# A change to a kernel

A Trainium2 kernel in raw Bass. Each change is traced through the code before it is run; then its result is given, and at the end why.

## The inputs

From the reference program:

~~~python
D_MODEL = 1024
BATCH = 1
SEQ = 256
DEPTH = 2
HEAD_DIM = 64
N_SB_HEADS = 12
SB_WIDTH = N_SB_HEADS * HEAD_DIM
N_MEM_HEADS = 4
MEM_WIDTH = N_MEM_HEADS * HEAD_DIM
MEM_TOKENS = 256
MIX_WIDTH = SB_WIDTH + MEM_WIDTH
POOL_WINDOWS = (2, 4, 8, 16)
N_POOL_GROUPS = len(POOL_WINDOWS)
POOL_WIDTH = SB_WIDTH
POOL_GROUP = POOL_WIDTH // N_POOL_GROUPS
D_FF = -(-8 * D_MODEL // (3 * 256)) * 256
SB_BLOCK = 128
N_A_LAYERS = DEPTH // 2
N_B_LAYERS = DEPTH - N_A_LAYERS
EPS = 1e-6
DEPTH_2 = 1
N_HEADS_A = 8
N_IDX_HEADS = 8
IDX_DIM = 32
TOPK_TOKENS = 256
N_HEADS_B = 8
N_KV_GROUPS_B = 2
HEADS_PER_GROUP = N_HEADS_B // N_KV_GROUPS_B
CMP_BLOCK = 32
CMP_STRIDE = 16
CMP_HIDDEN = 128
SLC_BLOCK = 64
N_SLC_BLOCKS = 16
WINDOW = 512
FORCED_SCORE = 1.0e4
N_BUCKETS = 32
MAX_DISTANCE = 128
D_FF_2 = 4 * D_MODEL
Q_BLOCK_A = 128
Q_BLOCK_B = 64
W_QA = N_HEADS_A * HEAD_DIM
W_KA = HEAD_DIM
W_VA = HEAD_DIM
W_QI = N_IDX_HEADS * IDX_DIM
W_KI = IDX_DIM
W_WI = N_IDX_HEADS
def setup_inputs(seed=0):
    out = dict(first_inputs(seed))
    for name, value in second_inputs(seed + 1).items():
        if name != "x":
            out[name + "_2"] = value
    return out
def setup_inputs(seed=0):
    import zlib
    import numpy as np
    out = dict(_drawn_inputs(seed))
    spreads = {}
    factors = {'mem_norm': 8.0,
     'kv_norm': 2.841,
     'b_norm_mix': 4.897,
     'norm_mix_2': 3.283,
     'cmp_pe_k_2': 8.0,
     'cmp_pe_v_2': 3.078,
     'norm_mlp_2': 3.141,
     'norm_final_2': 2.727}
    for name, (base, spread) in spreads.items():
        noise = np.random.default_rng([zlib.crc32(name.encode()), seed]).standard_normal(out[name].shape)
        drawn = base * np.exp(spread * noise) if base else spread * noise
        out[name] = __import__('jax').numpy.asarray(drawn.astype(out[name].dtype))
    for name, factor in factors.items():
        out[name] = (out[name] * factor).astype(out[name].dtype)
    return out
~~~

## The kernel

This version passes the check below. Parts that the changes do not touch are left out, as marked.

~~~python
from contextlib import ExitStack
import numpy as np
import concourse.bass as bass
from concourse import mybir
S = 256
D = 1024
P = 128
KC = D // P
FF1 = 2816
FF2 = 4096
SB = 768
HD = 64
# ... lines 13 to 16 left out
NEG = -1.0e30
TAKEN = -3.0e38
TABLE_J0 = 255
C_QA, C_KA, C_VA, C_QI, C_KI, C_WI, C_QB, C_KVB, C_GB = 0, 512, 576, 640, 896, 928, 936, 1448, 2216
C_KC, C_VC, C_KS, C_VS, C_KW, C_VW = (C_KVB + 128 * n for n in range(6))
# ... lines 22 to 26 left out
U0, G0, EMPTIED_BY, PAIR = {}, {}, [], []
_u = 0
for _n, _c, _g, _e in JOBS:
    U0[_n], G0[_n] = _u, len(EMPTIED_BY)
# ... lines 31 to 34 left out
def emptied(g, engine):
    return EMPTIED_BY[:g + 1].count(engine)
# ... lines 37 to 44 left out
A0 = {"mem_a": 0, "mem_b": 4, "nsa": 8, "dsa": 24}
O0 = {"mem_a": 0, "sb": 2, "mem_b": 8, "nsa": 10, "dsa": 14}
def build(nc, A):
    fp32, f32r, i32 = mybir.dt.float32, mybir.dt.float32r, mybir.dt.int32
    ACT, ALU, AX = mybir.ActivationFunctionType, mybir.AluOpType, mybir.AxisListType
    ctx = ExitStack()
    with ctx:
        def sem(name):
            return ctx.enter_context(nc.semaphore(name))
        first = (nc.sbuf_base + 31) // 32 * 32
        plan = {"at": 0}
        def place(name, cols, dt=fp32, at=None):
            if at is None:
                at = plan["at"]
                plan["at"] += cols
            return nc.alloc_sbuf_tensor_at(name, [P, cols], dt, offset=first + 4 * at)
        w_lo = place("w_lo", NRAW * UNIT, f32r)
        raw = place("raw", NRAW * UNIT, at=0)
        w_hi = place("w_hi", NRAW * UNIT, f32r)
        x_sb = place("x_sb", 2 * D)
        a_hi = place("a_hi", KC * S, f32r)
        a_lo = place("a_lo", KC * S, f32r)
# ... lines 67 to 72 stand in the diff
        h_hi = place("h_hi", 32 * S, f32r)
        h_lo = place("h_lo", 32 * S, f32r)
        r2 = plan["at"]
        xn = place("xn", 2 * D)
        kvm = place("kvm", 2 * 2 * 512)
        work_b = plan["at"]
# ... lines 79 to 85 stand in the diff
        pct = place("pct", 512)
        cw = place("cw", 706)
        gates = place("gates", 2 * 2 * D, at=r2)
        mlp_a = place("mlp_a", 2 * 1024, at=r2)
        mlp_b = place("mlp_b", 2 * 1024, at=work_b)
        gfin = place("gfin", D, at=work_b)
        assert first + 4 * plan["at"] <= nc.sbuf_usable_end, (first + 4 * plan["at"], nc.sbuf_usable_end)
        cur = {"at": r1}
        def over(name, cols):
            t = place(name, cols, at=cur["at"])
            cur["at"] += cols
            assert cur["at"] <= r2, name
            return t
# ... lines 99 to 105 left out
        stage = over("stage", 512 + 16)
# ... lines 107 to 111 left out
        qB = over("qB", 2 * D)
        qTB = over("qTB", 8 * S)
        kTB = over("kTB", 6 * S)
        mkTB = over("mkTB", 512)
        sbE = over("sbE", 2 * 384)
        sbL = over("sbL", 2 * 384)
        sbW = over("sbW", 2 * 384)
        cur["at"] = r1
# ... lines 120 to 125 stand in the diff
        s_hi, s_lo, s_mm = sem("hi_split"), sem("lo_split"), sem("unit_multiplied")
        s_gact, s_gdve = sem("groups_emptied_act"), sem("groups_emptied_dve")
        s_x, s_mem, s_cst, s_pin, s_out = (sem(n) for n in ("x_loaded", "mem_loaded", "consts_loaded",
                                                                  "pool_loaded", "out_stored"))
        s_tabp, s_tab, s_tabd, s_strip = sem("table_product"), sem("table_copied"), sem("table_stored"), sem("strips_loaded")
        s_gamT, s_gam = sem("gamma_transposed"), sem("gamma_copied")
        s_ssq, s_rst, s_half, s_sig = sem("squares_summed"), sem("rms_inverted"), sem("half_multiplied"), sem("gates_ready")
        s_tp, s_nhi, s_nlo = sem("normed_transposed"), sem("normed_hi"), sem("normed_lo")
        s_dve, s_act = sem("dve_chain"), sem("act_chain")
        s_gfin, s_tin, s_sbc = sem("final_gamma_loaded"), sem("table_inputs_loaded"), sem("sb_consts_loaded")
        s_pool, s_poolc, s_grp = sem("pooled"), sem("pooled_copied"), sem("grouped")
        s_ghi, s_glo = sem("grouped_hi"), sem("grouped_lo")
        s_qk, s_qkc = sem("qk_transposed"), sem("qk_copied")
        s_lg, s_m, s_e, s_p = sem("logits"), sem("row_max"), sem("exps"), sem("probs")
        s_pt, s_ptc, s_pv = sem("probs_transposed"), sem("probsT_copied"), sem("values_mixed")
        s_ohi, s_olo = sem("pair_hi"), sem("pair_lo")
        s_z, s_sbe, s_sbl, s_tri, s_arg, s_wt, s_sbpv = (sem(n) for n in ("sb_scores", "sb_log1p", "sb_softplus",
            "sb_summed", "sb_exponent", "sb_weights", "sb_mixed"))
        s_sg, s_hb, s_ht, s_hhi, s_hlo = (sem(n) for n in ("gate_act", "hidden", "hidden_transposed",
                                                         "hidden_hi", "hidden_lo"))
        s_x2p, s_x2h, s_x2, s_gel, s_cmpp, s_cmpc = (sem(n) for n in ("cmp_tokens", "cmp_hi", "cmp_lo",
            "cmp_gelu", "cmp_kv", "cmp_kv_copied"))
        s_uarg, s_tanh = sem("gelu_arg"), sem("gelu_tanh")
        s_clg, s_clm, s_cex, s_cp, s_cpt, s_cptc = (sem(n) for n in ("cmp_logits", "cmp_shifted", "cmp_exps",
            "cmp_probs", "cmp_probsT", "cmp_probsT_copied"))
# ... lines 151 to 156 stand in the diff
        s_peT, s_pec, s_x2t = sem("embeddings_transposed"), sem("embeddings_copied"), sem("cmp_tokens_transposed")
        def tok(t, cols, T):
            return t[:, T * cols:(T + 1) * cols]
        def ch(t, c, n=1):
# ... lines 161 to 163 left out
        def bank(b, lo=0, hi=512):
            return ps[:, b, lo:hi]
        def pair_banks(q, lo=0, hi=512):
# ... lines 167 to 173 left out
        nmax = [tiny[:, 16 + 2 * n:18 + 2 * n] for n in range(2)]
        rsum = [tiny[:, 20 + 2 * n:22 + 2 * n] for n in range(2)]
        rrec = [tiny[:, 24 + 2 * n:26 + 2 * n] for n in range(2)]
        cmx, csum, crec = (tiny[:, 32 + 16 * n:48 + 16 * n] for n in range(3))
        gb = tiny[:, 80:128]
        wi = tiny[:, 128:144]
        top8 = tiny[:, 144:160]
# ... lines 181 to 192 left out
        def _(sp):
            sp.dma_start(ident[:, :], A["ident"]).then_inc(s_cst, 16)
            sp.dma_start(gamrow[0:NGROW, :], A["gamma_rows"]).then_inc(s_cst, 16)
# ... lines 196 to 238 left out
        def _(pool):
# ... lines 240 to 248 left out
            for n, kv in enumerate(("k", "v")):
                pool.dma_start(per[16 * n:16 * n + 16, :], A[f"cmp_pe_{kv}_2"].rearrange("(j r) d -> j (r d)", r=2))\
                    .then_inc(s_ind, 16)
                pool.dma_start(w2[:, HD * n:HD * n + HD], A[f"cmp_w2_{kv}_2"]).then_inc(s_ind, 16)
            pool.wait_ge(s_mm, U0["down2"] + 1)
            pool.dma_start(gfin[:, :], A["norm_final_2"].partition_broadcast(P)).then_inc(s_gfin, 16)
        @block.scalar
        def _(act):
            A_ = nc.scalar.activation
            chain = [0]
            def link(ins):
                chain[0] += 1
                ins.then_inc(s_act, 1)
                act.wait_ge(s_act, chain[0])
            def split_hi(us, i=0, n=UNIT):
                act.wait_ge(s_raw[us % NRAW], 16 * (us // NRAW + 1) + 16 * i)
                if not (isinstance(i, int) and us + 4 * i < NRAW):
                    act.wait_ge(s_mm, 4 * i + us - NRAW + 1)
                A_(ring(w_hi, us)[:, 0:n], ring(raw, us)[:, 0:n], ACT.Copy).then_inc(s_hi, 1)
# ... lines 268 to 276 left out
            def transposed_hi(k, dsts, banks):
                for r in banks:
                    act.wait_ge(s_tp, 4 * k + r + 1)
                    for j in range(2):
                        for g, hi in dsts:
                            c = 2 * r + j
                            src = bank(4 + r, S * j, S * j + S)
                            if g is None:
                                ins = A_(ch(hi, c), src, ACT.Copy)
                            else:
                                ins = A_(ch(hi, c), src, ACT.Copy, scale=gam[:, g + c:g + c + 1])
                    ins.then_inc(s_nhi, 1)
            def enter_norm(norm, prev, set_, dsts, following):
                split_hi(U0[following])
                split_hi(U0[following] + 1)
                transposed_hi(SET[set_], dsts, (0, 1))
                act.wait_ge(s_gdve, emptied(G0[prev], "dve"))
                squares(norm, x_sb, 0)
# ... lines 295 to 313 stand in the diff
                        a = a0 + i - 1
                        act.wait_ge(s_pt, a + 1)
                        if a >= 2:
                            act.wait_ge(s_pv, a - 1)
                        wd = units[i - 1]["w"][1][1]
# ... lines 319 to 330 stand in the diff
            def presplit(name):
                for j in range(2):
                    split_hi(U0[name] + j)
# ... lines 334 to 336 left out
            def empty_group(g, view, norm, func=ACT.Copy, hi=512):
# ... lines 338 to 340 left out
                ins.then_inc(s_gact, 1)
# ... lines 342 to 359 left out
            def empty_wide(name, dst, units, norm, then):
                act.wait_ge(s_mm, U0[name] + units)
# ... lines 362 to 370 left out
            act.wait_ge(s_mm, U0["mem_a"] + 2)
            empty_group(G0["mem_a"], both(kvm[:, 0:1024], 512, 0), "mem")
            for r in range(4):
                act.wait_ge(s_pool, r + 1)
                A_(poolT[0:96, 512 * r:512 * r + 512], ps[0:96, 4 + r, :], ACT.Copy).then_inc(s_poolc, 1)
            act.wait_ge(s_mm, U0["mem_b"] + 2)
            empty_group(G0["mem_b"], both(kvm[:, 1024:2048], 512, 0), "mem")
            presplit("a_out")
            for c in range(6):
                act.wait_ge(s_grp, c + 1)
                g = 8 * len(GAMMAS) + c
                A_(ch(m_hi, c), bank(c % 4, 0, S), ACT.Copy, scale=gam[:, g:g + 1]).then_inc(s_ghi, 1)
            def q_copy(k, dst, b, scale):
                act.wait_ge(s_qk, k + 1)
                A_(dst, bank(b), ACT.Copy, scale=scale).then_inc(s_qkc, 1)
            act.wait_ge(s_tabp, 1)
# ... lines 387 to 393 stand in the diff
                def body(bs, i, last=False, final=False):
                    b_of = bs + 2 * i
                    if not last:
                        for q in range(1 if final else 2):
                            split_hi(U0[name] + 2 * bs + 2 + q, i)
                        act.wait_ge(s_mm, U0[name] + 2 * bs + 2 + 4 * i)
                        if not isinstance(b_of, int) or b_of >= 2:
                            act.wait_ge(s_gdve, emptied(G0[name] - 1, "dve") + b_of - 1)
                        for T in range(2):
                            g0 = 1024 * (bs % 2) + 256 * T
                            ins = A_(mlp_a[:, g0:g0 + 256], bank(2 * PAIR[G0[name] + bs] + T, 0, 256), ACT.Sigmoid,
                                     scale=rst[norm][:, T:T + 1])
# ... lines 406 to 408 left out
                    if last or not isinstance(b_of, int) or b_of >= 1:
                        b = bs - 1
                        act.wait_ge(s_ht, done + b + 1 + 2 * i)
                        A_(h_hi[:, bass.ds(512 * b + 1024 * i, 512)], bank(4 + b % 2), ACT.Copy).then_inc(s_hhi, 1)
# ... lines 413 to 427 left out
            for b in range(3):
# ... lines 429 to 431 left out
                act.wait_ge(s_mm, U0["kv"] + 2 * b + 2)
# ... lines 433 to 440 left out
            for i in range(NSB + 3):
                if i < NSB:
# ... lines 443 to 446 left out
                    link(A_(e, bank(L0 + i % 4, 0, 384), ACT.Abs))
                    link(A_(e, e, ACT.Exp, scale=-1.0))
                    A_(e, e, ACT.Ln, bias=1.0).then_inc(s_sbe, 1)
                if 1 <= i <= NSB:
                    act.wait_ge(s_arg, i)
                    w = sbW[:, 384 * ((i - 1) % 2):384 * ((i - 1) % 2) + 384]
# ... lines 453 to 459 stand in the diff
            gated_act("b_gu", 11, "b_ffn")
            rest("b_down", 11)
            enter_norm("final1", "b_down", "mix2", [(GCOL["norm_mix_2"], a_hi)], "front")
# ... lines 463 to 467 left out
            for b in range(5):
                us = U0["front"] + 2 * b + 2
# ... lines 470 to 477 left out
                act.wait_ge(s_mm, min(us, U0["cmp"]))
                n = 512 if b < 4 else 192
                empty_group(G0["front"] + b, both(front, W_FRONT, 512 * b, n), "front", hi=n)
            act.wait_ge(s_gact, emptied(G0["front_rest"], "act"))
            A_(gb.rearrange("p (t n) -> p t n", t=2), both(front, W_FRONT, C_GB, 24), ACT.Sigmoid).then_inc(s_gb, 1)
            act.preload_act_table(ACT.Exp)
            act.wait_ge(s_peT, 1)
            A_(peT, bank(6, 0, 32), ACT.Copy).then_inc(s_pec, 1)
            act.wait_ge(s_x2p, 1)
            A_(x2h, pb[:, 0:960], ACT.Copy).then_inc(s_x2h, 1)
# ... lines 488 to 490 left out
            def index_relu(h):
# ... lines 492 to 494 left out
                A_(pt[:, 512 * (h % 2):512 * (h % 2) + 512], bank(L0 + h % 2), ACT.Relu).then_inc(s_rl, 1)
# ... lines 496 to 498 left out
            A_(gth, ga2, ACT.Tanh).then_inc(s_tanh, 1)
# ... lines 500 to 503 left out
            A_(vcmp, bank(7, 0, 128), ACT.Copy).then_inc(s_cmpc, 1)
            for h in range(4, 8):
                index_relu(h)
            def gate_block(b):
                act.wait_ge(s_mm, U0["gates"] + 2 * b + 2)
                empty_group(G0["gates"] + b, both(gates, 2 * D, 512 * b), "front")
            act.wait_ge(s_clm, 1)
            A_(pc_v, pc_v, ACT.Exp).then_inc(s_cex, 1)
            split_hi(U0["gates"] + 2)
            act.wait_ge(s_cpt, 1)
# ... lines 514 to 526 stand in the diff
            presplit("branch_b")
            split_hi(U0["out2"])
            transposed_hi(SET["branches"], [(None, a_hi)], (0, 1))
            split_hi(U0["out2"] + 1)
# ... lines 531 to 534 left out
            def up2(bs, i, last=False, final=False):
                b_of = bs + 2 * i
                if not last:
                    for q in range(1 if final else 2):
                        split_hi(U0["up2"] + 2 * bs + 2 + q, i)
                    act.wait_ge(s_mm, U0["up2"] + 2 * bs + 2 + 4 * i)
                    if not isinstance(b_of, int) or b_of >= 2:
                        act.wait_ge(s_hb, b_of - 1)
                    for T in range(2):
                        r0 = 1024 * (bs % 2) + 512 * T
                        ins = A_(mlp_a[:, r0:r0 + 512], bank(2 * PAIR[G0["up2"] + bs] + T), ACT.Relu,
                                 scale=rst["mlp2"][:, T:T + 1])
                    ins.then_inc(s_gact, 1)
# ... lines 548 to 564 left out
            for nb in range(2):
                act.wait_ge(s_gdve, emptied(G0["down2"] + nb, "dve"))
                squares("final2", x_sb, nb)
        @block.vector
        def _(dve):
            V = nc.vector
            chain = [0]
            def link(ins):
                chain[0] += 1
                ins.then_inc(s_dve, 1)
                dve.wait_ge(s_dve, chain[0])
# ... lines 576 to 599 left out
            def transposed_lo(k, dsts, banks):
                for r in banks:
                    dve.wait_ge(s_nhi, 4 * k + r + 1)
                    for j in range(2):
                        for g, hi, lo in dsts:
                            c = 2 * r + j
                            src, h = bank(4 + r, S * j, S * j + S), ch(hi, c).bitcast(fp32)
# ... lines 607 to 612 left out
            def half_done(name, nb, units):
                if nb == 0:
                    dve.wait_ge(s_half, HALF[name] + 1)
                else:
                    dve.wait_ge(s_mm, U0[name] + units)
            def add_to_x(name, units, nb):
                half_done(name, nb, units)
                v = x_sb[:, :].rearrange("p (t n) -> p t n", t=2)[:, :, 512 * nb:512 * nb + 512]
                V.tensor_tensor(v, v, pair_banks(PAIR[G0[name] + nb]), ALU.add).then_inc(s_gdve, 1)
            def enter_norm(norm, prev, units, set_, dsts, following):
                split_lo(U0[following])
                split_lo(U0[following] + 1)
                add_to_x(prev, units, 0)
                transposed_lo(SET[set_], dsts, (0,))
                add_to_x(prev, units, 1)
                transposed_lo(SET[set_], dsts, (1, 2, 3))
                inverse_rms(norm).then_inc(s_rst, 1)
            def pair_lo(end):
                o, c = end
# ... lines 632 to 678 stand in the diff
            link(V.memset(pc[:, :], 0.0))
            dve.wait_ge(s_gam, 1)
            g1, g2 = GCOL["norm_mix_2"], GCOL["final_norm"]
            V.tensor_tensor(gam[:, g1:g1 + 8], gam[:, g1:g1 + 8], gam[:, g2:g2 + 8], ALU.mult).then_inc(s_dve, 1)
            chain[0] += 1
# ... lines 684 to 701 left out
            for c in range(6):
                dve.wait_ge(s_ghi, c + 1)
                g = 8 * len(GAMMAS) + c
                V.scalar_tensor_tensor(ch(m_lo, c), bank(c % 4, 0, S), gam[:, g:g + 1], ch(m_hi, c).bitcast(fp32),
                                       ALU.mult, ALU.subtract).then_inc(s_glo, 1)
            softmax_units("mem_a", MEM_UNITS["mem_a"])
            rest("a_out", 4)
            def gated_dve(name, done, norm):
                def body(bs, i, last=False, final=False):
                    b_of = bs + 2 * i
                    if not last:
# ... lines 713 to 717 left out
                        def times(dst, lo, sem_):
# ... lines 719 to 796 left out
            for n in range(2):
                dve.wait_ge(s_x2t, n + 1)
                for par in range(2):
                    for g in range(2):
                        src = ps[64 * par:64 * par + 64, 4 + n, S * g + par:S * g + par + 1]
                        src = bass.AP(src.tensor, src.offset, [src.ap[0], [2, 16], [16, 15]])
                        pe_ = peT[64 * par:64 * par + 64, 16 * n:16 * n + 1]
                        pe_ = bass.AP(pe_.tensor, pe_.offset, [pe_.ap[0], [1, 16], [0, 15]])
                        dst = pb[64 * par:64 * par + 64, 480 * n:480 * n + 480]\
# ... lines 806 to 820 left out
            def index_sum(h):
# ... lines 822 to 824 left out
                for T in range(2):
                    r = pt[:, 512 * (h % 2) + 256 * T:512 * (h % 2) + 256 * T + 256]
                    s_ = sc[:, 256 * T:256 * T + 256]
# ... lines 828 to 837 left out
            V.tensor_tensor(gel, gth, ga1, ALU.mult).then_inc(s_gel, 1)
# ... lines 839 to 842 left out
            for T in range(2):
                for odd in range(2):
# ... lines 845 to 848 left out
                    src = bank(4 + odd, 60 * T, 60 * T + 60).rearrange("p (h n) -> p h n", h=4)
# ... lines 850 to 858 left out
            link(V.tensor_scalar(csum, csum, 1.0e-30, None, ALU.max))
            link(V.reciprocal(crec, csum))
            dve.wait_ge(s_gb, 1)
            link(V.tensor_tensor(crec.rearrange("p (t n) -> p t n", t=2), crec.rearrange("p (t n) -> p t n", t=2),
                                 gb.rearrange("p (t n) -> p t n", t=2)[:, :, 0:8], ALU.mult))
            V.tensor_tensor(pc_v, pc_v, per_row(crec), ALU.mult).then_inc(s_cp, 1)
            split_lo(U0["gates"] + 2)
# ... lines 866 to 888 stand in the diff
            dve.wait_ge(s_sig, 1)
            for nb in range(2):
                v = gv[:, :, 512 * nb:512 * nb + 512]
                V.tensor_tensor(v, v, pair_banks(PAIR[G0["branch_a"] + nb]), ALU.mult).then_inc(s_gdve, 1)
# ... lines 893 to 895 left out
            for nb in range(2):
# ... lines 897 to 899 left out
                V.tensor_tensor(vb, vb, pair_banks(PAIR[G0["branch_b"] + nb]), ALU.mult).then_inc(s_gdve, 1)
                dve.wait_ge(s_gdve, emptied(G0["branch_b"] + nb, "dve"))
                V.tensor_tensor(va, va, vb, ALU.add).then_inc(s_mx, 1)
# ... lines 903 to 907 left out
            def up2(bs, i, last=False, final=False):
                b_of = bs + 2 * i
                if not last:
                    for q in range(1 if final else 2):
                        split_lo(U0["up2"] + 2 * bs + 2 + q, i)
                    dve.wait_ge(s_gact, emptied(G0["up2"] - 1, "act") + b_of + 1)
# ... lines 914 to 940 left out
        def _(pe):
            MM = nc.tensor.matmul
            def group_free(g):
                before = [h for h in range(g) if PAIR[h] == PAIR[g]]
                if before:
                    e = EMPTIED_BY[before[-1]]
                    pe.wait_ge(s_gact if e == "act" else s_gdve, emptied(before[-1], e))
            def mult_pieces(us, pieces, parts, first, last, before=None, need=None):
                wp = [ring(t, us) for t in (w_hi, w_lo)]
                for n, (c, b, wd, off) in enumerate(pieces):
                    if before and n in before:
                        before[n]()
                    if need:
                        need(c)
                    for pn, (ap_, wp_) in enumerate(PASSES):
                        for T in range(2):
                            ins = MM(ps[:, b + T, 0:wd], chT(parts[ap_], c, T), wp[wp_][:, off:off + wd],
                                     start=(c == first and pn == 0), stop=(c == last and pn == 2))
                return ins
            def block_unit(us, i, q, g, parts, wd=512, nk=4, before=None, need=None):
                pe.wait_ge(s_lo, us + 1 + 4 * i)
                mult_pieces(us, [(nk * q + k, 2 * PAIR[g], wd, wd * k) for k in range(nk)], parts, 0, KC - 1,
                            before, need).then_inc(s_mm, 1)
            def wide_job(name, n, parts, c0=0, before=None, need=None, tail=None, between=None):
# ... lines 965 to 985 left out
                for j in range(first_j, last_j):
                    us = U0[name] + j
# ... lines 988 to 993 left out
                    if j == n - 1 and name in HALF:
# ... lines 995 to 998 left out
                        columns(j, 1, (1,)).then_inc(s_mm, 1)
                    else:
                        mult_pieces(us, pieces, parts, *lim, before=calls, need=need)\
                            .then_inc(s_mm, 1)
                if last_j < n:
                    pe.wait_ge(s_lo, U0[name] + n - 1)
                    columns(n - 2, 0)
                    columns(n - 2, 1, (0,))
                    pe.wait_ge(s_lo, U0[name] + n)
                    columns(n - 1, 0).then_inc(s_half, 1)
                    columns(n - 2, 1, (1,)).then_inc(s_mm, 1)
# ... lines 1010 to 1012 left out
                    columns(n - 1, 1, (1,)).then_inc(s_mm, 1)
# ... lines 1014 to 1026 left out
            def flips(src, banks):
                for r in banks:
                    for j in range(2):
                        c = 2 * r + j
                        for T in range(2):
                            ins = nc.tensor.transpose(bank(4 + r, S * j + P * T, S * j + P * T + P),
                                                      src(T)[:, P * c:P * c + P], ident[:, :])
                    ins.then_inc(s_tp, 1)
            def x_flips(prev, nb):
                def call():
# ... lines 1037 to 1048 stand in the diff
                    if i + 1 < n:
                        ahead(i + 1)
                    if 1 <= i <= n:
                        a, u = a0 + i - 1, units[i - 1]
                        pe.wait_ge(s_p, a + 1)
                        if a >= 2:
                            pe.wait_ge(s_ptc, a - 1)
                        src = pb[:, 512 * (a % 2):512 * (a % 2) + 512]
                        for lo, to in u["tr"]:
                            ins = nc.tensor.transpose(bank(TB + a % 2, to, to + P), src[:, lo:lo + P], ident[:, :])
                        ins.then_inc(s_pt, 1)
                    if 2 <= i < n + 2:
                        a, u = a0 + i - 2, units[i - 2]
                        pe.wait_ge(s_ptc, a + 1)
                        if u["pair"][1] and u["pair"][0] >= 2:
# ... lines 1064 to 1071 stand in the diff
            pe.wait_ge(s_x, 16)
            flips(lambda T: tok(x_sb, D, T), range(4))
            pe.wait_ge(s_gam, 1)
            def mem_flip(r):
# ... lines 1076 to 1083 left out
            pe.wait_ge(s_gact, emptied(G0["in"] + 1, "act"))
# ... lines 1085 to 1093 left out
            pe.wait_ge(s_gact, emptied(G0["mem_b"], "act"))
# ... lines 1095 to 1118 left out
            pe.wait_ge(s_dve, 3)
            MM(ps[0:16, 6, 0:512], relb[0:33, :], onehot[0:33, :], start=True, stop=True).then_inc(s_tabp, 1)
            two_chunks(4, lambda c, T: tok(projA, D, T)[:, SB + P * c:SB + P * c + P])
            two_chunks(5, mem_keys(0))
            def mem_attention(stage, l, qT, mkT):
                def logits(h, u, b):
                    r = slice(64 * (h % 2), 64 * (h % 2) + 64)
                    for T in range(2):
                        ins = MM(bank(b, S * T, S * T + S), qT[r, S * (h // 2) + P * T:S * (h // 2) + P * T + P],
                                 mkT[r, S * (h // 2):S * (h // 2) + S], start=True, stop=True)
                    return ins
                def values(h, u, p_, o):
                    for M in range(2):
                        v0 = 1024 * l + 512 * M + 256 + HD * h
# ... lines 1133 to 1139 stand in the diff
            mem_attention("mem_a", 0, qTA, mkTA)
            pe.wait_ge(s_olo, 2)
            wide_job("a_out", 4, MH, tail=x_flips("a_out", 0))
            def gated_pe(name, done, set_, prev):
                need = normed(set_)
                def mult(bs, i):
# ... lines 1146 to 1148 left out
                    else:
                        pe.wait_ge(s_gdve, emptied(G0[name] - 1, "dve") + b_of - 1)
# ... lines 1151 to 1155 left out
                def flip(bs, i, bound=False):
                    b_of = bs + 2 * i
                    pe.wait_ge(s_gdve, emptied(G0[name] - 1, "dve") + b_of + 1)
# ... lines 1159 to 1267 left out
            for n in range(2):
                us = U0["cmp"] + n
# ... lines 1270 to 1276 left out
                ins.then_inc(s_mm, 1)
# ... lines 1278 to 1300 left out
            def q_head(slot0, h, T):
                return TT[64 * (h % 2):64 * (h % 2) + 64, S * (slot0 + h // 2) + P * T:S * (slot0 + h // 2) + P * T + P]
# ... lines 1303 to 1309 left out
            block_job("gates", 1, AH)
            pe.wait_ge(s_cp, 1)
            for hh in range(2):
                for T in range(2):
                    ins = nc.tensor.transpose(bank(7, S * hh + P * T, S * hh + P * T + P),
# ... lines 1315 to 1345 stand in the diff
                def call():
                    pe.wait_ge(s_mx, nb + 1)
                    flips(lambda T: tok(gates, 2 * D, T), (2 * nb, 2 * nb + 1))
                return call
            wide_job("branch_b", 2, MH, c0=4, tail=mix_flips(0))
            wide_job("out2", 4, AH, before={0: {2: mix_flips(1)}}, need=normed("branches"), tail=x_flips("out2", 0))
            up_need = normed("mlp2")
            def up_mult(bs, i):
# ... lines 1354 to 1356 left out
                else:
                    pe.wait_ge(s_gact, emptied(G0["up2"] - 1, "act") + b_of - 1)
# ... lines 1359 to 1386 left out
WHOLE, CAUSAL = ((0, 256), (256, 512)), ((0, 128), (128, 384))
def units_of(o0, chunk0, heads):
    out = []
    for h, branches in enumerate(heads):
        for n, b in enumerate(branches):
            end = h % 2 == 1 and n == len(branches) - 1
            out.append({"bias": None, "sel": False, "gate": None, "cmp": False, "head": h, "first": n == 0,
                        "last": n == len(branches) - 1, "pair": (o0 + h // 2, h % 2 == 0 and n == 0),
# ... lines 1395 to 1413 stand in the diff
    i = np.arange(P)
    le = (i[:, None] < i[None, :]).astype(np.float32)
    one = np.ones((P, P), np.float32)
    tri = -(i[:, None] >= i[None, :]).astype(np.float32)
    neg = np.where(le > 0, 0.0, NEG).astype(np.float32)
# ... lines 1419 to 1478 left out
~~~

## The check

Each version is built for the chip and then run in the instruction-level simulator with its race detector on. The run must end, and the outputs must be finite and agree with the reference within bounds. A version can fail by a data race, a semaphore race, a deadlock, NaN or inf, wrong values, a read of memory that it has not written, or a refusal by the build. The simulator fills memory that was never written with NaN and refuses most reads of bytes that still belong to an earlier tile.

## Change 1, to the kernel above

~~~diff
--- before.py
+++ after.py
@@ -67,6 +67,7 @@
         m_hi = place("m_hi", KC * S, f32r)
         m_lo = place("m_lo", KC * S, f32r)
         ident = place("ident", P)
+        ident_r = place("ident_r", P, f32r)
         gam = place("gam", NGROW + 2)
         tiny = place("tiny", 256)
         r1 = plan["at"]
@@ -79,7 +80,7 @@
         pb = place("pb", 2 * 512)
         pt = place("pt", 2 * 512)
         sc = place("sc", 512)
-        sel = place("sel", 512)
+        sel = place("sel", 512, f32r)
         sbc = place("sbc", 2 * P + 768, at=plan["at"] - 1024)
         caus = place("caus", 512)
         pc = place("pc", 512)
@@ -120,6 +121,7 @@
         strip = over("strip", 16 * 384)
         front = over("front", 2 * W_FRONT)
         TT = over("TT", 16 * S)
+        prob = over("prob", 3 * 384)
         ps = ctx.enter_context(nc.psum_tensor("ps", [P, 8, 512], fp32))
         L0, TB, OB = 4, 6, 2
         s_raw = [sem(f"raw_loaded{i}") for i in range(NRAW)]
@@ -151,6 +153,8 @@
         s_gb, s_ix, s_rl, s_ac = (sem(n) for n in ("head_gates", "index_products", "index_relu",
                                                        "index_summed"))
         s_mx = sem("branches_mixed")
+        s_sel = sem("selection_ready")
+        s_idr = sem("identity_rounded")
         s_fin = sem("final_rows")
         s_ind = sem("cmp_inputs_loaded")
         s_gm = sem("gated_product")
@@ -295,19 +299,18 @@
                 transposed_hi(SET[set_], dsts, (2, 3))
                 act.wait_ge(s_gdve, emptied(G0[prev] + 1, "dve"))
                 squares(norm, x_sb, 1)
-            def softmax_units(stage, units, psum_logits, beside=None):
+            def softmax_units(stage, units):
                 a0, n = A0[stage], len(units)
                 for i in range(n + 3):
                     if i < n:
                         a = a0 + i
                         act.wait_ge(s_m, a + 1)
                         w = units[i]["w"]
-                        if psum_logits and a >= 2:
+                        if a >= 2:
                             act.wait_ge(s_pt, a - 1)
                         for T in range(2):
-                            dst = pb[:, 512 * (a % 2) + w[T][0]:512 * (a % 2) + w[T][1]]
-                            src = bank(L0 + a % 2, *w[T]) if psum_logits else dst
-                            ins = A_(dst, src, ACT.Exp, bias=nmax[a % 2][:, T:T + 1],
+                            ins = A_(pb[:, 512 * (a % 2) + w[T][0]:512 * (a % 2) + w[T][1]],
+                                     bank(L0 + a % 2, *w[T]), ACT.Exp, bias=nmax[a % 2][:, T:T + 1],
                                      accum_out=rsum[a % 2][:, T:T + 1])
                         ins.then_inc(s_e, 1)
                     if 1 <= i <= n:
@@ -319,12 +322,12 @@
                         A_(pt[:, 512 * (a % 2):512 * (a % 2) + wd], bank(TB + a % 2, 0, wd), ACT.Copy).then_inc(s_ptc, 1)
                     if i >= 3 and units[i - 3]["end"] is not None:
                         pair_hi(units[i - 3]["end"], s_pv, a0 + i - 2)
-                    if beside:
-                        beside(i)
             def pair_hi(end, sem_, val):
                 o, c = end
                 act.wait_ge(sem_, val)
                 A_(ch(m_hi, c), bank(OB + o % 2, 0, S), ACT.Copy).then_inc(s_ohi, 1)
+            act.wait_ge(s_cst, 32)
+            A_(ident_r[:, :], ident[:, :], ACT.Copy).then_inc(s_idr, 1)
             act.wait_ge(s_gamT, 1)
             A_(gam[:, 0:NGROW], bank(0, 0, NGROW), ACT.Copy).then_inc(s_gam, 1)
             act.wait_ge(s_gam, 1)
@@ -387,7 +390,7 @@
             A_(stage[0:16, 0:512], ps[0:16, 6, 0:512], ACT.Copy).then_inc(s_tab, 1)
             q_copy(0, qTA[:, :], 4, HD ** -0.5)
             q_copy(1, mkTA[:, :], 5, 1.0)
-            softmax_units("mem_a", MEM_UNITS["mem_a"], True)
+            softmax_units("mem_a", MEM_UNITS["mem_a"])
             rest("a_out", 4)
             def gated_act(name, done, norm):
                 act.wait_ge(s_rst, NORM[norm] + 1)
@@ -453,7 +456,7 @@
                     A_(w, w, ACT.Exp).then_inc(s_wt, 1)
                 if i >= 3 and (i - 3) % 2:
                     pair_hi((O0["sb"] + (i - 3) // 2, (i - 3) // 2), s_sbpv, i - 2)
-            softmax_units("mem_b", MEM_UNITS["mem_b"], True)
+            softmax_units("mem_b", MEM_UNITS["mem_b"])
             rest("b_out", 4)
             enter_norm("b_ffn", "b_out", "b_ffn", [(GCOL["b_norm_ffn"], a_hi)], "b_gu")
             act.preload_act_table(ACT.Sigmoid)
@@ -514,13 +517,27 @@
             A_(pct[:, :], bank(7), ACT.Copy).then_inc(s_cptc, 1)
             split_hi(U0["gates"] + 3)
             gate_block(0)
-            def beside(i):
+            n, a0 = len(CAUSAL_UNITS), A0["nsa"]
+            for i in range(n + 5):
+                if i < n:
+                    a = a0 + i
+                    act.wait_ge(s_m, a + 1)
+                    for T, (lo, hi) in enumerate(CAUSAL):
+                        v = prob[:, 384 * (a % 3) + lo:384 * (a % 3) + hi]
+                        ins = A_(v, v, ACT.Exp, bias=nmax[a % 2][:, T:T + 1], scale=-1.0,
+                                 accum_out=rsum[a % 2][:, T:T + 1])
+                    ins.then_inc(s_e, 1)
                 if i in GATE_EMPTY:
                     gate_block(GATE_EMPTY[i])
+                if 2 <= i < n + 2:
+                    a = a0 + i - 2
+                    act.wait_ge(s_pt, a + 1)
+                    act.wait_ge(s_pv, a - 1)
+                    A_(pt[:, 512 * (a % 2):512 * (a % 2) + 384], bank(TB + a % 2, 0, 384), ACT.Copy).then_inc(s_ptc, 1)
+                if 4 <= i < n + 4 and CAUSAL_UNITS[i - 4]["end"] is not None:
+                    pair_hi(CAUSAL_UNITS[i - 4]["end"], s_pv, a0 + i - 3)
                 if i in GATE_SPLIT:
                     split_hi(U0["gates"] + GATE_SPLIT[i])
-            softmax_units("nsa", NSA_UNITS, False, beside)
-            softmax_units("dsa", DSA_UNITS, False)
             for n in range(2):
                 v = both(gates, 2 * D, D * n, D)
                 A_(v, v, ACT.Sigmoid).then_inc(s_sig, 1)
@@ -632,47 +649,25 @@
                 dve.wait_ge(s_ohi, o + 1)
                 V.tensor_tensor(ch(m_lo, c), bank(OB + o % 2, 0, S), ch(m_hi, c).bitcast(fp32),
                                 ALU.subtract).then_inc(s_olo, 1)
-            def softmax_units(stage, units, beside=None):
+            def softmax_units(stage, units):
                 a0, n = A0[stage], len(units)
                 for i in range(n + 3):
                     if i < n:
-                        a, u = a0 + i, units[i]
+                        a = a0 + i
                         dve.wait_ge(s_lg, a + 1)
-                        if u["bias"] is None:
-                            V.tensor_reduce(nmax[a % 2], bank(L0 + a % 2).rearrange("p (t n) -> p t n", t=2),
-                                            AX.X, ALU.max, negate=True).then_inc(s_m, 1)
-                        else:
-                            dve.wait_ge(s_pt, a - 1)
-                            rows = [pb[:, 512 * (a % 2) + lo:512 * (a % 2) + hi] for lo, hi in u["w"]]
-                            for T, (lo, hi) in enumerate(u["w"]):
-                                b0 = 384 * u["bias"] + TABLE_J0 + 128 * T
-                                add = V.tensor_tensor(rows[T], bank(L0 + a % 2, lo, hi),
-                                                      strip[:, b0:b0 - (hi - lo):-1], ALU.add)
-                            link(add)
-                            if u["sel"]:
-                                for T in range(2):
-                                    n_ = 128 + 128 * T
-                                    add = V.tensor_tensor(rows[T], rows[T], sel[:, 256 * T:256 * T + n_], ALU.add)
-                                link(add)
-                            for T in range(2):
-                                ins = V.tensor_reduce(nmax[a % 2][:, T:T + 1], rows[T], AX.X, ALU.max, negate=True)
-                            ins.then_inc(s_m, 1)
+                        V.tensor_reduce(nmax[a % 2], bank(L0 + a % 2).rearrange("p (t n) -> p t n", t=2),
+                                        AX.X, ALU.max, negate=True).then_inc(s_m, 1)
                     if 1 <= i <= n:
                         a, u = a0 + i - 1, units[i - 1]
                         dve.wait_ge(s_e, a + 1)
                         r = rrec[a % 2]
                         link(V.reciprocal(r, rsum[a % 2]))
-                        if u["gate"] is not None:
-                            g = gb.rearrange("p (t n) -> p t n", t=2)[:, :, u["gate"]]
-                            link(V.tensor_tensor(r, r, g, ALU.mult))
                         for T, (lo, hi) in enumerate(u["w"]):
                             v = pb[:, 512 * (a % 2) + lo:512 * (a % 2) + hi]
                             ins = V.tensor_scalar(v, v, r[:, T:T + 1], None, ALU.mult)
                         ins.then_inc(s_p, 1)
                     if i >= 3 and units[i - 3]["end"] is not None:
                         pair_lo(units[i - 3]["end"])
-                    if beside:
-                        beside(i)
             V.memset(relb[32:33, :], NEG).then_inc(s_dve, 1)
             V.memset(cw[:, 60:80], 0.0).then_inc(s_dve, 1)
             chain[0] += 2
@@ -866,23 +861,58 @@
             split_lo(U0["gates"] + 3)
             dve.wait_ge(s_ac, 8)
             link(V.tensor_tensor(sc[:, :], sc[:, :], caus[:, :], ALU.add))
-            def top_round():
-                for T in range(2):
-                    last = V.max(top8[:, 8 * T:8 * T + 8], sc[:, 256 * T:256 * T + 256])
-                link(last)
-                for T in range(2):
-                    s_ = sc[:, 256 * T:256 * T + 256]
-                    last = V.match_replace(s_, top8[:, 8 * T:8 * T + 8], s_, TAKEN)
-                link(last)
-            def beside(i):
+            def marked(ins):
+                chain[0] += 1
+                ins.then_inc(s_dve, 1)
+                return chain[0]
+            n, a0 = len(CAUSAL_UNITS), A0["nsa"]
+            replaced = 0
+            for i in range(n + 5):
+                if 1 <= i <= n:
+                    a = a0 + i - 1
+                    dve.wait_ge(s_e, a + 1)
+                    inverted = marked(V.reciprocal(rrec[a % 2], rsum[a % 2]))
+                if i < n:
+                    a, u = a0 + i, CAUSAL_UNITS[i]
+                    dve.wait_ge(s_lg, a + 1)
+                    if i >= 3:
+                        dve.wait_ge(s_pt, a - 2)
+                    for T, (lo, hi) in enumerate(CAUSAL):
+                        b0 = 384 * u["bias"] + TABLE_J0 + 128 * T
+                        ins = V.tensor_tensor_reduce(prob[:, 384 * (a % 3) + lo:384 * (a % 3) + hi],
+                                                     bank(L0 + a % 2, lo, hi), strip[:, b0:b0 - (hi - lo):-1],
+                                                     -1.0, -NEG, ALU.add, ALU.min, nmax[a % 2][:, T:T + 1])
+                    ins.then_inc(s_m, 1)
+                if i in TOP_STEPS:
+                    if replaced:
+                        dve.wait_ge(s_dve, replaced)
+                    for T, (lo, hi) in enumerate(KEYS):
+                        ins = V.max(top8[:, 8 * T:8 * T + 8], sc[:, lo:hi])
+                    found = marked(ins)
+                if 1 <= i <= n:
+                    a, u = a0 + i - 1, CAUSAL_UNITS[i - 1]
+                    dve.wait_ge(s_dve, inverted)
+                    for T, (lo, hi) in enumerate(CAUSAL):
+                        v = prob[:, 384 * (a % 3) + lo:384 * (a % 3) + hi]
+                        r = rrec[a % 2][:, T:T + 1]
+                        if u["gate"] is None:
+                            ins = V.tensor_scalar(v, v, r, None, ALU.mult)
+                        else:
+                            g = 24 * T + u["gate"]
+                            ins = V.tensor_scalar(v, v, r, gb[:, g:g + 1], ALU.mult, ALU.mult)
+                    ins.then_inc(s_p, 1)
+                if i in TOP_STEPS:
+                    dve.wait_ge(s_dve, found)
+                    for T, (lo, hi) in enumerate(KEYS):
+                        ins = V.match_replace(sc[:, lo:hi], top8[:, 8 * T:8 * T + 8], sc[:, lo:hi], TAKEN)
+                    replaced = marked(ins)
+                if i == TOP_STEPS[-1] + 1:
+                    dve.wait_ge(s_dve, replaced)
+                    V.tensor_scalar(sel[:, :], sc[:, :], TAKEN, NEG, ALU.not_equal, ALU.mult).then_inc(s_sel, 1)
+                if 4 <= i < n + 4 and CAUSAL_UNITS[i - 4]["end"] is not None:
+                    pair_lo(CAUSAL_UNITS[i - 4]["end"])
                 if i in GATE_SPLIT:
                     split_lo(U0["gates"] + GATE_SPLIT[i])
-                if i in TOP_STEPS:
-                    top_round()
-                if i == TOP_STEPS[-1] + 1:
-                    link(V.tensor_scalar(sel[:, :], sc[:, :], TAKEN, NEG, ALU.not_equal, ALU.mult))
-            softmax_units("nsa", NSA_UNITS, beside)
-            softmax_units("dsa", DSA_UNITS)
             gv = gates[:, :].rearrange("p (t n) -> p t n", t=2)
             split_lo(U0["branch_b"])
             dve.wait_ge(s_mm, U0["branch_a"] + 2)
@@ -1037,12 +1067,12 @@
                     pe.wait_ge(s_gdve, emptied(G0[prev] + nb, "dve"))
                     flips(lambda T: tok(x_sb, D, T), (2 * nb, 2 * nb + 1))
                 return call
-            def softmax_units(stage, units, logits, values, free, beside=None):
+            def softmax_units(stage, units, logits, values):
                 a0, n = A0[stage], len(units)
                 def ahead(i):
                     a = a0 + i
-                    if i >= 2 or stage == "dsa":
-                        pe.wait_ge(free, a - 1)
+                    if i >= 2:
+                        pe.wait_ge(s_e, a - 1)
                     logits(i, units[i], L0 + a % 2).then_inc(s_lg, 1)
                 ahead(0)
                 for i in range(n + 3):
@@ -1064,8 +1094,6 @@
                             pe.wait_ge(s_olo, u["pair"][0] - 1)
                         values(i - 2, u, pt[:, 512 * (a % 2):512 * (a % 2) + 512], OB + u["pair"][0] % 2)\
                             .then_inc(s_pv, 1)
-                    if beside:
-                        beside(i)
             MH, AH, HH = (m_hi, m_lo), (a_hi, a_lo), (h_hi, h_lo)
             pe.wait_ge(s_cst, 32)
             nc.tensor.transpose(bank(0, 0, NGROW), gamrow[0:NGROW, :], ident[0:NGROW, 0:NGROW]).then_inc(s_gamT, 1)
@@ -1133,7 +1161,7 @@
                         ins = MM(ps[64 * (h % 2):64 * (h % 2) + 64, o, 0:S], kvm[:, v0:v0 + HD],
                                  p_[:, S * M:S * M + S], start=(M == 0), stop=(M == 1))
                     return ins
-                softmax_units(stage, MEM_UNITS[stage], logits, values, s_e)
+                softmax_units(stage, MEM_UNITS[stage], logits, values)
             pe.wait_ge(s_qkc, 2)
             pe.wait_ge(s_glo, 6)
             pe.wait_ge(s_tab, 1)
@@ -1315,31 +1343,59 @@
                                               pc[:, S * T + P * hh:S * T + P * hh + P], ident[:, :])
             ins.then_inc(s_cpt, 1)
             pe.wait_ge(s_cptc, 1)
-            def beside(i):
+            def gate_piece(n):
+                u, k = 2 + n // 4, n % 4
+                us, g = U0["gates"] + u, G0["gates"] + u // 2
+                if n % 8 == 0:
+                    group_free(g)
+                if k == 0:
+                    pe.wait_ge(s_lo, us + 1)
+                ins = mult_pieces(us, [(4 * (u % 2) + k, 2 * PAIR[g], 512, 512 * k)], AH, 0, KC - 1)
+                if k == 3:
+                    ins.then_inc(s_mm, 1)
+            pe.wait_ge(s_idr, 1)
+            n, a0 = len(CAUSAL_UNITS), A0["nsa"]
+            for i in range(n + 3):
+                if i < n:
+                    a, u = a0 + i, CAUSAL_UNITS[i]
+                    h, b = u["head"], L0 + a % 2
+                    if i >= 2:
+                        pe.wait_ge(s_m, a - 1)
+                    k_ = TT[64 * (h % 2):64 * (h % 2) + 64, S * u["k"]:S * u["k"] + S]
+                    if u["sel"]:
+                        pe.wait_ge(s_sel, 1)
+                    for T, (lo, hi) in enumerate(CAUSAL):
+                        ins = MM(bank(b, lo, hi), q_head(u["q"], h, T), k_[:, 0:hi - lo], start=True,
+                                 stop=not u["sel"])
+                        if u["sel"]:
+                            ins = MM(bank(b, lo, hi), ident_r[:, :], sel[:, S * T:S * T + hi - lo], start=False,
+                                     stop=True)
+                    ins.then_inc(s_lg, 1)
+                if 2 <= i < n + 2:
+                    a = a0 + i - 2
+                    pe.wait_ge(s_p, a + 1)
+                    pe.wait_ge(s_ptc, a - 1)
+                    for c in range(3):
+                        ins = nc.tensor.transpose(bank(TB + a % 2, P * c, P * c + P),
+                                                  prob[:, 384 * (a % 3) + P * c:384 * (a % 3) + P * c + P], ident[:, :])
+                    ins.then_inc(s_pt, 1)
                 if i in GATE_STEPS:
-                    u = GATE_STEPS[i]
-                    if u % 2 == 0:
-                        group_free(G0["gates"] + u // 2)
-                    block_unit(U0["gates"] + u, 0, u % 2, G0["gates"] + u // 2, AH)
-            def causal_attention(stage, units, q_slot, beside=None):
-                def logits(i, u, b):
-                    h = u["head"]
-                    k_ = TT[64 * (h % 2):64 * (h % 2) + 64, S * u["k"]:S * u["k"] + S]
-                    MM(bank(b, 0, P), q_head(q_slot, h, 0), k_[:, 0:P], start=True, stop=True)
-                    return MM(bank(b, P, P + S), q_head(q_slot, h, 1), k_, start=True, stop=True)
-                def values(i, u, p_, o):
-                    h = u["head"]
-                    out = ps[64 * (h % 2):64 * (h % 2) + 64, o, 0:S]
+                    gate_piece(GATE_STEPS[i])
+                if i >= 3:
+                    a, u = a0 + i - 3, CAUSAL_UNITS[i - 3]
+                    h, o = u["head"], u["pair"][0]
+                    pe.wait_ge(s_ptc, a + 1)
+                    if u["pair"][1]:
+                        pe.wait_ge(s_olo, o - 1)
+                    p_ = pt[:, 512 * (a % 2):512 * (a % 2) + 512]
+                    out = ps[64 * (h % 2):64 * (h % 2) + 64, OB + o % 2, 0:S]
                     if u["cmp"]:
                         q0 = 32 * (h % 4)
                         MM(out, vcmp[q0:q0 + 15, HD * (h // 4):HD * (h // 4) + HD],
                            pct[q0:q0 + 15, S * (h // 4):S * (h // 4) + S], start=True, stop=False)
                     v = [tok(front, W_FRONT, T)[:, u["v"]:u["v"] + HD] for T in range(2)]
                     MM(out, v[0], p_[:, 0:S], start=u["first"] and not u["cmp"], stop=False)
-                    return MM(out[:, P:S], v[1], p_[:, S:S + P], start=False, stop=u["last"])
-                softmax_units(stage, units, logits, values, s_m, beside)
-            causal_attention("nsa", NSA_UNITS, 4, beside)
-            causal_attention("dsa", DSA_UNITS, 0)
+                    MM(out[:, P:S], v[1], p_[:, S:S + P], start=False, stop=u["last"]).then_inc(s_pv, 1)
             pe.wait_ge(s_olo, O0["dsa"] + 4)
             wide_job("branch_a", 2, MH)
             def mix_flips(nb):
@@ -1395,19 +1451,17 @@
                         "end": (o0 + h // 2, chunk0 + h // 2) if end else None, **b})
     return out
 TR_WHOLE = [(256 * T + 128 * M, 256 * M + 128 * T) for M in range(2) for T in range(2)]
-TR_CAUSAL = [(0, 0), (128, 128), (256, 256)]
 MEM_UNITS = {s: units_of(O0[s], 6, [[{"w": WHOLE, "tr": TR_WHOLE}]] * 4) for s in ("mem_a", "mem_b")}
-NSA_UNITS = units_of(O0["nsa"], 4, [[
-    {"w": CAUSAL, "tr": TR_CAUSAL, "bias": 8 + h, "gate": 8 + h, "k": 12 + h // 4, "v": C_VS + HD * (h // 4),
-     "cmp": True},
-    {"w": CAUSAL, "tr": TR_CAUSAL, "bias": 8 + h, "gate": 16 + h, "k": 14 + h // 4, "v": C_VW + HD * (h // 4)}]
-    for h in range(8)])
-DSA_UNITS = units_of(O0["dsa"], 0, [[
-    {"w": CAUSAL, "tr": TR_CAUSAL, "bias": h, "sel": True, "k": 10, "v": C_VA}] for h in range(8)])
-GATE_STEPS = {2 * u - 3: u for u in range(2, 8)}
-GATE_SPLIT = {3: 4, 5: 5, 7: 6, 9: 7, 11: 8, 17: 9}
-GATE_EMPTY = {4 * b: b for b in range(1, 4)}
-TOP_STEPS = range(2, 18, 2)
+KEYS = ((0, 128), (256, 512))
+CAUSAL_UNITS = units_of(O0["nsa"], 4, [[
+    {"bias": 8 + h, "gate": 8 + h, "k": 12 + h // 4, "v": C_VS + HD * (h // 4), "q": 4, "cmp": True},
+    {"bias": 8 + h, "gate": 16 + h, "k": 14 + h // 4, "v": C_VW + HD * (h // 4), "q": 4}]
+    for h in range(8)]) + units_of(O0["dsa"], 0, [[
+        {"bias": h, "sel": True, "k": 10, "v": C_VA, "q": 0}] for h in range(8)])
+GATE_STEPS = {n + n // 8: n for n in range(24)}
+GATE_EMPTY = {9 * b - 1: b for b in range(1, 4)}
+GATE_SPLIT = {3: 4, 6: 5, 10: 6, 12: 7, 15: 8, 19: 9}
+TOP_STEPS = (0, 1, 2, 4, 5, 7, 8, 9)
 assert len(TOP_STEPS) == S // 4 // 8
 def _constants():
     import math
~~~

### Trace

1. The diff, in order.
 - Layout: adds `ident_r` (128 f32r columns), makes `sel` f32r, and adds `prob` (three slots of 384) after `TT`.
 - Semaphores: adds `s_sel` and `s_idr`.
 - ACT: the shared `softmax_units` keeps only the memory case. `ident_r` is copied at the start. A new 29-trip loop covers 24 causal units.
 - DVE: same split. `tensor_tensor_reduce` replaces add plus max, the top-k steps are interleaved, and `sel` signals `s_sel`.
 - PE: new loop of 27 trips. The selection mask is added by a matmul with `ident_r`, and gate units are issued in quarter pieces.
 - Tables: `KEYS`, `CAUSAL_UNITS`, `GATE_*` and `TOP_STEPS` change.

2. Space in the overlay. `strip` 6144 + `front` 4480 (C_GB 2216 plus 24 gives W_FRONT 2240, as 4·512+192 confirms) + `TT` 4096 + `prob` 1152 = 15872 columns. The region r1..r2 is `h_hi` plus `h_lo`, 16384 columns, so the `over` assertion holds. `prob` lies at 14720..15872, inside `h_lo`'s upper part. The b-layer hidden uses 22·256 = 5632 columns of `h_lo`, ending at 13824, so it does not touch `prob`. The `up2` hidden comes after the attention.

3. Total space. `split_hi` counts raw loads by `us // NRAW + 1` and adds 16 per four units, so NRAW is 4. Pieces at `512 * k`, k to 3, make UNIT 2048. The rings take 65536 B. The other permanent columns are x 2048, a 4096, m 4096, identities 256, tiny 256, h 16384, xn 2048, kvm 2048, pb and pt 2048, five of 512, and cw 706: 36546 columns, 146184 B. With `gam` the sum is 211720 + 4·(NGROW+2). NGROW is at most 128 because `gamrow[0:NGROW]` is indexed by partition, giving at most 212240. The Trainium skill's SBUF page puts about 208 KiB (212992 B) in use after the descriptor scratch. That leaves at least 752 B before `nc.sbuf_base`, whose value is not printed. The sum fits, narrowly.

4. New operands. `ident_r` is written by an ACT copy after `act.wait_ge(s_cst, 32)`, and PE waits `s_idr`. `sel` is written as f32r by `tensor_scalar`, just as `m_lo` is written by DVE. The mask matmul therefore has two rounded f32r operands. Its product is `ident.T @ sel`, whose rows are queries. -1e30 plus zeros stays finite.

5. Does the mixed accumulation survive the `has_written` rule? For T=0: q·k with `start=True`, then the mask with `start=False`, on columns 0–128. Only then does T=1 open with `start=True`, clearing the bank's bits after T=0 is complete. The T=1 mask then adds on 128–384. The groups never interleave in the bank.

6. Arithmetic of `tensor_tensor_reduce`. Read as scale -1, seed 1e30, add, min, it gives v = -(logit+bias) and `nmax` = min v = -max. ACT computes exp(-v + nmax), the right softmax. Doubly masked entries are 2e30, and an unmasked entry is below the seed. One input is PSUM and the other SBUF, so the one-PSUM-tensor limit holds. The Trainium skill does not give this call's argument order.

7. Logit banks. PE unit a waits `s_m >= a-1`, so unit a-2 has been read. a=10 waits 9, the mark of unit 8. For units 8 and 9, banks 4 and 5 last held index and cmp logits. PE has passed `s_cp`, after DVE's work, and `s_cptc`, after ACT's relus.

8. `prob` slots. DVE at i=3 (a=11, slot 2) reuses unit 8's slot and waits `s_pt >= 9`, which is unit 8 transposed. i=23 (a=31) waits 29, unit 28. Both CAUSAL ranges together fill 0..384 before any transpose reads them.

9. `nmax` and `rsum` have only two slots. At trip i DVE waits `s_e >= a0+i`, so unit i-1's exps are done before `nmax` of unit i overwrites unit i-2's. ACT writes `rsum` of unit i after `s_m` for i. The reciprocal of unit i-2 ran in trip i-1, with `dve.wait_ge(s_dve, inverted)` there, before that `s_m`. Safe.

10. `rrec` read after write is covered by the wait on `inverted`. Its slot is rewritten two units later. The wait on the intervening unit's reciprocal comes after the older scaling in DVE's strict FIFO. For `s_dve`, the increments of `inverted`, `found` and `replaced` come from one engine in program order, so each threshold names one instruction.

11. Top-k. The first `max` follows the linked causal add. Later ones wait `replaced`, and each `match_replace` waits `found`. Eight steps equal S//4//8. `KEYS` leaves columns 128..256 unreplaced for T=0, but the mask read is `hi-lo` = 128 wide there. Future keys are masked anyway, and 64 of 128 keeps every causal choice. `sel` is written at i=10; PE first needs it at i=16.

12. Transposes and values. PE trip 2 (a=8) waits `s_p` 9 and `s_ptc` 7. ACT's copy of unit 8 waits `s_pt` 9 and `s_pv` 7, and PE trip 3 waits `s_ptc` 9. Middle, PE trip 11: unit 19 transposed... corrected in the next step.

13. At trip 11 the transposed unit has index 9, a=17, waiting `s_p` 18 and `s_ptc` 16. Values there are index 8, the first of pair 12, waiting `s_olo >= 11`; pair 10 ended at index 3, so DVE lowers it in trip 7. Pair 15, index 18, at PE trip 21 needs pair 13 (end index 15), DVE trip 19. Pair 17 at trip 25 needs pair 15 (end index 19), DVE trip 23. Last: index 23 transposed in trip 25, valued in 26, emptied by ACT and DVE in 27; their range is 29.

14. Could the gate pieces deadlock? Pieces 0–7 run in PE trips 0–7, 8–15 in 9–16, 16–23 in 18–25. ACT empties group 1 in trip 8 and group 2 in 17, before PE's `group_free` at 9 and 18. Group 3 empties at 26. ACT trip 8 needs `s_m` of unit index 8, available from PE trip 8's logits. No cycle.

15. Splits. Unit 4 is split at trip 3 and used at 9; unit 5 at 6, used at 13; unit 6 at 10, used at 18; unit 7 at 12, used at 22. The ring release for unit 6 (unit 2, done trip 3), 7 (unit 3, trip 7), 8 (unit 4, trip 12) and 9 (unit 5, trip 16) precedes the splits at 10, 12, 15 and 19. `s_mm` rises once per unit at k==3, as before. Start and stop fall on chunks 0 and 7.

16. Removed waits. The old `dve.wait_ge(s_pt, a-1)` guarded `pb`, which the causal loop no longer uses. `pt` was last read by index sums, finished on DVE before the first `s_m` that ACT waits for. The mem loops retain `s_e`, `s_pt` and `s_ptc`.

17. No printed line yields a fault. The riskiest access is DVE's reuse of `prob` over three slots, closed by `dve.wait_ge(s_pt, a - 2)`. Remaining doubt lies in the narrow space margin and in the builder's handling of the new reduce and the mixed-dtype accumulation. The forecast is a pass.

Verdict before the run: it passes the check (chance of passing: 79 in 100).

### Result

The version failed with a data race.

~~~text
RaceCondition: Single-core race (core 0)
READ(gates_74) without proper synchronization with prior op WRITE(gates_74) which is Activation instruction #506, but this READ is only synchronized with Activation instructions through #504.
Prior Instruction I-1532 : ACT Activation wait:S[rms_inverted]>=7 out=[dt.float32@gates_74_set+1536:[[4096, 128], [1, 512]]] in=[dt.float32@ps_set:[[4096, 128], [1, 512]], 0, dt.float32@tiny_60_set+178:[[256, 128], [1, 1]], 0] func=ActivationFunctionType.Copy 
Current Instruction I-1537 : ACT Activation out=[dt.float32@gates_74_set+1024:[[4096, 128], [2048, 2], [1, 1024]]] in=[dt.float32@gates_74_set+1024:[[4096, 128], [2048, 2], [1, 1024]], 0, 1, 0] func=ActivationFunctionType.Sigmoid  update:S[gates_ready]++1
~~~

## Trying a fix

ACT's sigmoid, I-1537, reads `gates_74` from column 1024 in both token halves, while ACT's own copy I-1532, instruction #506, writes columns 1536..2047; ACT is synchronized with itself only through #504. The write is the first half of `gate_block(3)`. `GATE_EMPTY = {9 * b - 1: b ...}` moved it from trip 12 to trip 26. ACT's last wait after that is in trip 27, `s_pv` 32 for the last pair. PE's last value product waits `s_ptc` 32, raised by ACT's copy in trip 25, before the gate copy. Nothing therefore orders the gate copy's write before the sigmoid. A completion wait on group 3 is one repair. `s_gact`, raised by the second copy of `empty_group`, supplies it, as before the sigmoid of `gb`. Blocks 0 to 2 are followed by exchanges that PE and DVE return.

~~~diff
--- before.py
+++ after.py
@@ -539,4 +539,5 @@
                 if i in GATE_SPLIT:
                     split_hi(U0["gates"] + GATE_SPLIT[i])
+            act.wait_ge(s_gact, emptied(G0["gates"] + 3, "act"))
             for n in range(2):
                 v = both(gates, 2 * D, D * n, D)
~~~

The wait makes ACT see its own last gate copy finished before either sigmoid, and the increment sits on the later of the two copies, so both halves are covered. The increment precedes the wait on ACT, so no deadlock can follow, and no space changes. The count comes from the table that PE's `group_free` already uses. The remaining risk is a second fault behind this one, in the later stages or in the numeric comparison, which the first run did not reach. Chance of passing: 87 in 100.

The patched version passed the check.

The run confirms that waiting on block 3's increment orders the copy before its reader; the patched version was not run on a chip. The patch cures the fault. Only the second sigmoid reads block 3, so the first, on columns 0 to 1023 of each token half, is held back without need. That the increment sits on the second copy rests partly on the left-out start of `empty_group`. No part of the change is given up.

## Why change 1 failed

The deciding rule is the message's: the checker wants a wait that proves the write complete, or an explicit drain, even between two ACT instructions when the later one reads what the earlier one wrote.

In the passing kernel `gate_block(3)` stood in trip 12 of the `nsa` softmax loop. Later copies on ACT, PE's waits on `s_ptc` and ACT's waits on `s_pv` led back to ACT and covered it.

Harm on a chip is unclear. The Trainium skill's VectorE page measures stale same-engine reads back to back, one intervening DVE op removing them; here the block's other copy, `pair_hi` and a sigmoid intervene, and all of them run on ScalarE.

The trace in hindsight. Step 14 held the fact, "Group 3 empties at 26", but asked only whether the gate pieces deadlock. No step visited the block's reader, the sigmoid loop printed as context just below ACT's new loop. ACT's queue order was in effect taken to be enough between the emptying copy and the sigmoid, although the printed code uses `link` and `act.wait_ge(s_gact, ...)` for such pairs, as before `A_(gb.rearrange(...` with `emptied(G0["front_rest"], "act")`. The patched version follows that pattern.

Step 13 traced the tail of the loop without asking which ACT instructions the last `s_pv` wait proves complete; setting ACT's last trips beside `GATE_EMPTY` would have raised the question. Step 16 listed removed waits but not the ordering lost when `gate_block(3)` moved. Step 17's "No printed line yields a fault" is therefore false.

To carry over. When a change moves a write toward the end of a software-pipelined loop, find its next reader, even on the same engine, and check which instructions the waits before that read prove complete. Cover that an earlier position got from later loop traffic can vanish in the final trips.
